# A change to a kernel

A Trainium2 kernel in Tile. Each change is traced through the code before it is run; then its result is given, and at the end why.

## The inputs

From the reference program:

~~~python
D_MODEL = 1024
BATCH = 1
SEQ = 256
DEPTH = 2
HEAD_DIM = 64
N_Q_HEADS = 8
N_KV_HEADS = 2
GQA_GROUP = N_Q_HEADS // N_KV_HEADS
ATTN_WIDTH = N_Q_HEADS * HEAD_DIM
KV_WIDTH = N_KV_HEADS * HEAD_DIM
QKV_COLS = ATTN_WIDTH + 2 * KV_WIDTH
CONV_WIDTH = D_MODEL - ATTN_WIDTH
IN_COLS = QKV_COLS + 3 * CONV_WIDTH
D_FF = 2752
BLOCK = 128
WINDOW = 128
N_BUCKETS = 32
MAX_DISTANCE = 128
GRID_W = 64
ROPE_THETA = 10000.0
SHORT_K = 3
HYENA_EMB = 33
HYENA_FILTER_WIDTH = 64
HYENA_MIN_DECAY = math.log(1e-2) / 0.3
HYENA_MAX_DECAY = math.log(1e-2) / 1.5
EPS = 1e-6
NEG_INF = -1e30
N_EVEN = (DEPTH + 1) // 2
N_ODD = DEPTH // 2
DEPTH_2 = 1
MEM_LEN = 256
LRU_WIDTH = 512
LRU_BLOCKS = 8
LRU_BLOCK = LRU_WIDTH // LRU_BLOCKS
CONV_WIDTH_2 = 4
LRU_C = 8.0
MLA_HEADS = 8
QK_NOPE = 64
QK_ROPE = 32
QK_HEAD = QK_NOPE + QK_ROPE
V_DIM = 64
Q_LORA = 256
KV_LORA = 128
MLA_WIDTH = MLA_HEADS * V_DIM
Q_BLOCK = 128
MIX_WIDTH = LRU_WIDTH + MLA_WIDTH
OFF_Y = LRU_WIDTH
MEM_HEADS = 4
def setup_inputs(seed=0):
    out = dict(first_inputs(seed))
    for name, value in second_inputs(seed + 1).items():
        if name != "x":
            out[name + "_2"] = value
    return out
def setup_inputs(seed=0):
    import zlib
    import numpy as np
    out = dict(_drawn_inputs(seed))
    spreads = {}
    factors = {'rel_table': 3.23,
     'norm_g': 3.282,
     'a_qk_g': 8.0,
     'a_sink': 8.0,
     'b_conv_b': 7.248,
     'c_qk_g': 8.0,
     'd_conv_b': 4.168,
     'd_f_b1': 4.389,
     'd_f_b2': 4.673,
     'd_f_b3': 3.906,
     'd_f_freq': 7.364,
     'lru_b_a_2': 64.0,
     'lru_b_i_2': 64.0,
     'q_a_norm_2': 2.679,
     'mla_q_norm_2': 3.827,
     'mla_k_norm_2': 2.885,
     'mem_attn_norm_2': 8.0,
     'mem_norm_2': 8.0,
     'mem_q_norm_2': 8.0,
     'mem_k_norm_2': 8.0,
     'ffn_conv_b_2': 64.0,
     'lru_conv_b_2': 3.65,
     'lru_out_norm_2': 4.334,
     'mla_out_norm_2': 4.944,
     'ffn_norm_2': 8.0}
    for name, (base, spread) in spreads.items():
        noise = np.random.default_rng([zlib.crc32(name.encode()), seed]).standard_normal(out[name].shape)
        drawn = base * np.exp(spread * noise) if base else spread * noise
        out[name] = __import__('jax').numpy.asarray(drawn.astype(out[name].dtype))
    for name, factor in factors.items():
        out[name] = (out[name] * factor).astype(out[name].dtype)
    return out
~~~

## The kernel

This version passes the check below. Parts that the changes do not touch are left out, as marked.

~~~python
import math
from contextlib import ExitStack
import numpy as np
import concourse.bass as bass
import concourse.bacc as bacc
import concourse.tile as tile
from concourse import mybir
from concourse.bass_utils import run_bass_kernel_spmd
F32 = mybir.dt.float32
F32R = mybir.dt.float32r
I32 = mybir.dt.int32
AF = mybir.ActivationFunctionType
ALU = mybir.AluOpType
AX = mybir.AxisListType.X
PSUM = bass.MemoryType.PSUM
DRAM = bass.MemoryType.DRAM
P = 128
T = 256
# ... lines 19 to 25 left out
VECS = [
# ... lines 27 to 29 left out
    ("ffn_norm", 8), ("lru_conv_w", 32), ("lru_conv_b", 8), ("lru_b_a", 8), ("lru_b_i", 8),
# ... lines 31 to 41 left out
MATS = ["ident", "ones", "rotm", "rotc"]
def _shape_constants():
# ... lines 44 to 46 left out
    mats["ident"][i, i] = 1
# ... lines 48 to 54 left out
            mats["rotm"][m + 16, m] = -1
        else:
            mats["rotm"][m - 16, m] = 1
    sel6 = np.zeros((8, 6, P), f32)
    for h in range(8):
# ... lines 60 to 68 stand in the diff
    row, col = (t // 64).astype(f32), (t % 64).astype(f32)
    half = 32
    inv = (f32(10000.0) ** (-np.arange(0, half, 2, dtype=f32) / f32(half))).astype(f32)
    ang = np.concatenate([row[:, None] * inv, col[:, None] * inv], axis=1)
    rope = np.stack([np.cos(ang.astype(np.float64)), np.sin(ang.astype(np.float64))]).astype(f32)
    rope = np.tile(rope.transpose(2, 0, 1), (4, 1, 1)).reshape(P, 2 * T)
# ... lines 75 to 79 left out
    onehot = np.zeros((33, 512), f32)
    for j in range(512):
        onehot[bucket[j] if n[j] <= 128 else 32, j] = 1
    onehot[:, 511] = 0
    onehot[32, 511] = 1
    L = T
    tt = np.linspace(0.0, 1.0, L, dtype=f32)[:, None]
# ... lines 87 to 89 left out
    z = np.concatenate([tt, np.cos(fw).astype(f32), -np.sin(fw).astype(f32)], axis=1)
    zT = np.ascontiguousarray(z.T)
    deltas = np.abs(np.linspace(math.log(1e-2) / 0.3, math.log(1e-2) / 1.5, 512, dtype=f32))
    decay = np.exp((-tt * deltas).astype(np.float64)).astype(f32)
# ... lines 94 to 98 left out
    full = np.concatenate([Fr, Fi], axis=1)
# ... lines 100 to 102 left out
    Gr = wgt[:, None] * np.cos(th[:256].T)
    Gi = -wgt[:, None] * np.sin(th[:256].T)
    Gi[0] = np.cos(np.pi * np.arange(256)) / 512
    G = np.concatenate([Gr, Gi], axis=0)
    def tiles(a):
# ... lines 108 to 114 stand in the diff
PE_GROUPS = (2,)
M_SECS = [1, 0, 2, 4, 3, 5, 7, 6, 8]
def _pack(inp):
    f32 = np.float32
    out = {}
    def slabs(w):
        k, n = w.shape
        return w.reshape(k // P, P, n // P, P).transpose(2, 1, 0, 3).reshape(n // P, P, k // P * P)
    def stream(blocks):
        blocks = np.stack(blocks)
        pad = -len(blocks) % 8
        if pad:
            blocks = np.concatenate([blocks, np.zeros((pad, P, P), f32)])
        return blocks.reshape(-1, 8, P, P).transpose(0, 2, 1, 3).reshape(-1, P, 1024)
    def nk_stream(w):
        k, n = w.shape
        kp = -(-k // P) * P
        if kp != k:
            w = np.concatenate([w, w[2 * k - kp:]])
        b = w.reshape(kp // P, P, n // P, P).transpose(2, 0, 1, 3).reshape(-1, P, P)
        return stream(list(b))
    def pairs(a, b):
        return np.stack([a, b], axis=1).reshape(-1, P, 1024)
    def ffn(w1, w3, w2):
        a, b = slabs(w1[:, :2688]), slabs(w3[:, :2688])
        tail = slabs(np.concatenate([w1[:, 2688:], w3[:, 2688:]], axis=1))
        return [pairs(a, b), tail, nk_stream(w2)]
    hq = np.concatenate([np.r_[j * 64:(j + 1) * 64, (j + 4) * 64:(j + 5) * 64] for j in range(4)])
    eo = np.r_[0:64:2, 1:64:2]
    hq_eo = np.concatenate([np.r_[j * 64 + eo, (j + 4) * 64 + eo] for j in range(4)])
# ... lines 145 to 148 left out
    for l in range(2):
        ws += ffn(f1[l, 0], f3[l, 0], f2[l, 0])
        wi = w_in[l]
        if l == 0:
            ws.append(slabs(np.concatenate([wi[:, 512:640], wi[:, :512][:, hq], wi[:, 640:768]], axis=1)))
            u = slabs(wi[:, 768:])
            ws.append(u.reshape(3, 4, P, 1024)[[1, 2, 0]].transpose(1, 0, 2, 3).reshape(12, P, 1024))
        else:
            ws.append(slabs(np.concatenate(
                [wi[:, 512:640][:, k_eo], wi[:, :512][:, hq_eo], wi[:, 640:768]], axis=1)))
            u = slabs(wi[:, 768:]).reshape(3, 4, P, 1024)
# ... lines 160 to 162 left out
        ws.append(slabs(np.concatenate([wo[:512][hq], wo[512:]], axis=0)))
        ws += ffn(f1[l, 1], f3[l, 1], f2[l, 1])
    wi = inp["w_in_2"][0]
    ws.append(slabs(np.concatenate([wi[:, 1024:1408]] + [wi[:, 1408:1440]] * 4, axis=1)))
    ws.append(slabs(wi[:, :512]))
    uq = inp["w_uq_2"][0].reshape(256, 8, 96)
    uq = np.concatenate([uq[:, :, :64].reshape(256, 512),
                         uq[:, [0, 2, 1, 3, 4, 6, 5, 7], 64:].reshape(256, 256)], axis=1)
    ukv = inp["w_ukv_2"][0].reshape(128, 8, 128)
    ukv = np.concatenate([ukv[:, :, :64].reshape(128, 512), ukv[:, :, 64:].reshape(128, 512)], axis=1)
    bl = list(ukv.reshape(P, 8, P).transpose(1, 0, 2))
    bl += list(uq.reshape(2, P, 6, P).transpose(2, 0, 1, 3).reshape(12, P, P))
# ... lines 175 to 178 left out
    ws.append(mkv[:, 512:].reshape(4, 2, P, 512).transpose(0, 2, 1, 3).reshape(4, P, 1024))
    wo = inp["w_out_2"][0]
    ws.append(slabs(np.concatenate([wo[512:], wo[:512]], axis=0)))
# ... lines 182 to 186 left out
    out["wst"] = np.concatenate(ws)
    ms = []
    for l in range(2):
        m = np.ascontiguousarray(inp["w_mod"][l].T).reshape(9, 8, P, 1024)
        m = m[M_SECS].reshape(18, 4, P, 1024)
        if l == 0:
            for g in PE_GROUPS:
                o = M_SECS[g // 2] * D + g % 2 * 512
                m[g] = inp["w_mod"][0][:, o:o + 512].reshape(4, 2, P, 512).transpose(0, 2, 1, 3).reshape(4, P, 1024)
        ms.append(m.reshape(72, P, 1024))
    out["mst"] = np.concatenate(ms)
    def cols(a):
        return np.ascontiguousarray(a.reshape(-1, P).T)
    def rep(a):
        return np.tile(a.reshape(-1), P // a.size).reshape(P, 1)
# ... lines 202 to 207 left out
    v = {
        "norm_g": cols(inp["norm_g"]), "c": cols(inp["c"]), "b_mod": cols(inp["b_mod"]),
        "a_qg": rep(inp["a_qk_g"][0, 0]), "a_kg": rep(inp["a_qk_g"][0, 1]),
        "c_qg": rep(inp["c_qk_g"][0, 0][eo]), "c_kg": rep(inp["c_qk_g"][0, 1][eo]),
        "b_conv_w": cols(inp["b_conv_w"][0]), "b_conv_b": cols(inp["b_conv_b"][0]),
        "d_conv_w": cols(inp["d_conv_w"][0]), "d_conv_b": cols(inp["d_conv_b"][0]),
        "d_skip": cols(inp["d_skip"][0]),
        "f_b": pad(np.stack([inp["d_f_b1"][0], inp["d_f_b2"][0], inp["d_f_b3"][0]], axis=1)),
        "f_freq": pad(inp["d_f_freq"][0][:, None]),
# ... lines 217 to 223 stand in the diff
        "lru_out_norm": cols(inp["lru_out_norm_2"]), "mla_out_norm": cols(inp["mla_out_norm_2"]),
        "mem_qn": cols(inp["mem_q_norm_2"]), "mem_kn": cols(inp["mem_k_norm_2"]),
        "ffn_conv_w": cols(inp["ffn_conv_w_2"][0]), "ffn_conv_b": cols(inp["ffn_conv_b_2"][0]),
        "inv2": rep(inv2),
    }
    out["vec"] = np.concatenate([v[n] for n, _ in VECS], axis=1)
    def xt(a):
        return np.ascontiguousarray(a.reshape(T, 8, P).transpose(2, 1, 0).reshape(P, 8 * T))
    out["x"] = xt(inp["x"])
    out["mem"] = xt(inp["mem_2"])
    out["c"] = np.ascontiguousarray(inp["c"].reshape(1, D))
    out["pos"] = np.ascontiguousarray(inp["positions_2"].reshape(1, T))
    sk = inp["a_sink"][0].reshape(2, 4).T
    out["sink"] = np.ascontiguousarray(np.repeat(sk[:, :, None], 2, axis=2).reshape(1, 16))
# ... lines 238 to 240 left out
    for gi, nm in enumerate(("lru_w_a_2", "lru_w_i_2")):
        w = inp[nm][0]
        for b in range(8):
            o = (b % 2) * 64
            g[o:o + 64, b // 2, :, gi, o:o + 64] = w[:, b].transpose(1, 0, 2)
    out["lruw"] = g.reshape(P, -1)
    out.update(_shape_constants())
    small = np.zeros((64, 448), f32)
    small[:33, :T] = out.pop("zT")
# ... lines 250 to 253 left out
BASE = dict(P_MLA=-0.25, P_LRU=0.0, P_PAIR=0.0, P_MEMK=0.0, URG=0.2, AHEAD=1, LPEN=0.3, MPEN=0.6, RPEN=-0.1, DEBT=0.3)
# ... lines 255 to 271 left out
class Job:
    def __init__(self, gen, t, pen):
        self.gen, self.t, self.pen = gen, t, pen
# ... lines 275 to 277 left out
class Sched:
# ... lines 279 to 283 left out
    def spawn(self, gen, pen=0.0):
        j = Job(gen, self.cur.t if self.cur else 0.0, pen)
# ... lines 286 to 325 left out
    def put(self, ring, *tiles):
        ring.free += [(self.cur.t, b) for b in tiles]
        while ring.waiting and len(ring.free) >= ring.waiting[0][1]:
            j, n = ring.waiting.pop(0)
            self.pull(j, self.take(j, ring, n))
    def charge(self, e, cost, early=0.0, cols=0.0):
# ... lines 332 to 351 left out
    def run(self, main):
        while main.end.t is None:
            best = None
            for j in self.ready:
                hop = 0.0 if j.eng is None or (j.eng == j.want == "pe") else self.SAME if j.eng == j.want else self.CROSS
                pen = (j.pen() if callable(j.pen) else j.pen) + j.shift + j.shifts[j.want]
# ... lines 358 to 366 left out
class Engine:
    def __init__(self, sched, name, eng):
        self.sched, self.name, self.eng = sched, name, eng
    def __getattr__(self, op):
        f = getattr(self.eng, op)
        def call(*args, **kw):
# ... lines 373 to 379 left out
            early, cols = 0.0, 0.0
            if self.name == "pe":
                if args[1].dtype == F32R:
                    c, cols = max(0.107, n / 2400) + 0.0026, n
                else:
                    c, cols = max(4 * n / 2400, 0.216), 4 * n
# ... lines 386 to 401 left out
def _body(tc, ins, out, ctx, dbg=None):
# ... lines 403 to 406 left out
    spawn, fire, put = S.spawn, S.fire, S.put
# ... lines 408 to 410 left out
    const = ctx.enter_context(tc.tile_pool(name="const", bufs=1))
# ... lines 412 to 414 left out
    def tl(pool, shape, dt=F32, phase=0):
        uid[0] += 1
        n = 1
        for d in shape[1:]:
            n *= d
        full = -(-(n + phase) // 32) * 32
        if full == n or n == 20 or pool is psp or pool is dram:
            return pool.tile(shape, dt, tag=f"u{uid[0]}", name=f"u{uid[0]}")
        t = pool.tile([shape[0], full], dt, tag=f"u{uid[0]}", name=f"u{uid[0]}")[:, phase:phase + n]
        if len(shape) > 2:
            names = "abcd"[:len(shape) - 1]
            t = t.rearrange(f"p ({' '.join(names)}) -> p {' '.join(names)}", **dict(zip(names, shape[1:])))
        return t
    def moving(pool, n, cols=T):
# ... lines 429 to 436 left out
    xh, xl = moving(const, 8, T + 2), moving(const, 8, T + 2)
# ... lines 438 to 444 left out
    sc = ring(const, 12, [P, T])
    sm = ring(const, 24, [P, 20])
    mmr = ring(psp, 3, [P, 512])
    chb = ring(psp, 5, [P, 512])
    def V(name, i=0, n=1):
        o = VOFF[name][0] + i
        return vec0[:, o:o + n] if o < NVEC0 else vec1[:, o - NVEC0:o - NVEC0 + n]
    ident, ones = mat0[:, :P], mat0[:, P:]
# ... lines 453 to 455 left out
    def tok(t):
        return slice(t * P, (t + 1) * P)
    def halves(b):
        return b.rearrange("p (a b) -> p a b", a=2)
# ... lines 460 to 553 left out
    def tune(name):
        return TUNE.get((S.stage, name), BASE[name])
# ... lines 556 to 560 left out
        pe.matmul(ps, h, mh, start=first, stop=False)
        pe.matmul(ps, h, ml, start=False, stop=False)
        pe.matmul(ps, lo, mh, start=False, stop=last)
# ... lines 564 to 570 left out
    def slab_mms(n, mh, ml, cols, done, kev, parts=(range(7), (7,)), dst=None, pen=None):
        s = 0
        while s < n:
            g = min(n, 3) if s == 0 else 1
            held = []
            for pi, part in enumerate(parts):
                for j in range(g):
                    if pi == 0:
                        ps, = yield mmr, 1
                        w = yield from take()
                        held.append((ps, w))
                    ps, w = held[j]
                    for k in part:
                        yield kev[k]
                        yield "pe"
                        if dst is None:
                            first, last, o = pi == 0 and k == part[0], pi == len(parts) - 1 and k == part[-1], 0
                        else:
                            first, last, o = k == part[0], k == part[-1], dst[pi]
                        mm3(ps[:, o:o + cols], w, k, mh[:, k, :cols], ml[:, k, :cols], first, last)
                    if pi == len(parts) - 1:
                        put(hlr, w)
                        spawn(done(s + j, ps), pen(s + j) if pen else 0.0)
            s += g
    def block_mms(outs, mh, ml, done, kev, pen=0.0, both=None):
# ... lines 596 to 615 left out
        for tt in range(2):
# ... lines 617 to 622 left out
        for tt in range(2):
# ... lines 624 to 635 left out
    def rsqrt(r, s, width, tiles, after=None, urgent=True):
# ... lines 637 to 641 left out
        pen, job.pen = job.pen, tune("RPEN") if urgent else 0.0
# ... lines 643 to 659 left out
        job.pen = pen
# ... lines 661 to 664 left out
        for tt, c in enumerate((c0, c1)):
# ... lines 666 to 669 left out
    class Norm:
# ... lines 671 to 732 left out
        def feed(self, k, src, pen=0.0):
            spawn(self.scale(k, src), pen)
            spawn(self.square(src), pen)
        def kev(self, shift=None):
            return [self.need(k) for k in range(8)]
# ... lines 738 to 766 left out
    def gain_vec(name, rows=True):
        n = Norm(V(name, 0, 8), xh, xl)
        n.rows = rows
# ... lines 770 to 798 left out
    def ffn(l, i, nm, nxt):
        with tc.tile_pool(name=f"ffn{l}{i}", bufs=1) as sp:
            gh, gl = moving(sp, 22), moving(sp, 21)
            kev = [Event() for _ in range(22)]
            st = {j: Event() for j in range(21)}
            sl = {}
            def done(s, ps):
# ... lines 806 to 835 left out
                else:
# ... lines 837 to 842 left out
                    yield from split(gh[:, j], gl[:, j], t, kev[j])
# ... lines 844 to 848 left out
            yield from slab_mms(43, xh, xl, T + 2, done, nm.kev())
            gate = yield from gate_mod(l, 2 * i, 0.5)
            nx = yield from nxt()
            yield from block_mms([(n, range(22)) for n in range(8)], gh, gl,
                                 lambda n, ps: residual(n, ps, gate, nx), kev, both=21)
        return nx
    def v_transpose(src, dst):
        b, = yield chb, 1
        ps = halves(b)
        yield "pe"
        for kt in range(2):
            pe.transpose(ps[:, kt, :P], src[:, tok(kt)], ident)
        yield "act"
        act.activation(dst, ps[:, :, :P], AF.Copy)
        put(chb, b)
    def weigh(pr, prs, pts, vn, o0, flip=False):
# ... lines 865 to 867 left out
        for e in range(2):
            ps = halves(bs[e])
            yield "pe"
            for qt in range(2):
                for kt in range(2):
                    pe.transpose(ps[:, kt, tok(qt)], p4[:, e, qt, tok(kt)], ident)
        put(prs, pr)
        for e in range(2):
            ps = halves(bs[e])
            yield "act"
            if flip:
                for qt in range(2):
                    act.activation(pt[e][:, :, tok(qt)], ps[:, :, tok(qt)][:, :, ::-1], AF.Copy)
            else:
                act.activation(pt[e], ps, AF.Copy)
# ... lines 883 to 891 left out
    def attend(scores, scol, prs, pts, vn, o0, ev=None):
# ... lines 893 to 895 left out
        yield from scores([halves(b) for b in bs])
        tm = yield sm, 3
        mx, nm, den = (t[:, :4].rearrange("p (e q) -> p e q", e=2) for t in tm)
        for e in range(2):
            yield "dve"
            dve.tensor_reduce(mx[:, e], halves(bs[e]), AX, ALU.max)
# ... lines 902 to 906 left out
        for e in range(2):
            yield "act"
            for q in range(2):
                act.activation(p4[:, e, q], halves(bs[e])[:, q], AF.Exp, scale=scol[:, e, q:q + 1],
                               bias=nm[:, e, q:q + 1], accum_out=den[:, e, q:q + 1])
# ... lines 912 to 920 left out
    def head_roots(r, sqs, sels, width, nm=None, rest=None):
# ... lines 922 to 926 left out
        for tt in range(2):
            for i, (sq, sel) in enumerate(zip(sqs, sels)):
                pe.matmul(b[:, tt * n:(tt + 1) * n], sq[:, tok(tt)], sel, start=(i == 0), stop=(i == len(sqs) - 1))
        if rest is not None:
            for tt in range(2):
                pe.matmul(b[:, 2 * n + tt:2 * n + tt + 1], rest[0][:, tok(tt)], rest[1], start=True, stop=True)
# ... lines 933 to 942 left out
    def scaled_roots(r, b, n, width, nm, rest):
        tv, t2 = yield sm, 2
        yield "dve"
        dve.tensor_tensor(t2[:, :2], nm.cols[:, :2], nm.cols[:, :2], ALU.mult)
# ... lines 947 to 952 left out
        put(sm, t2)
        yield from rsqrt(r[:, :2 * n], tv[:, :2 * n], width, sm, (sm, tv))
    def head_rows(b, r, heads):
        w = P // len(heads[0])
        yield "pe"
# ... lines 958 to 971 stand in the diff
            kev = [Event() for _ in range(8)]
            tq = [tl(sp, [P, T]) for _ in range(4)]
            qf = [tl(sp, [P, T]) for _ in range(4)]
            kk = tl(sp, [P, T])
            b6 = tl(sp, [P, 6])
            g2 = tl(sp, [P, 1])
# ... lines 978 to 985 stand in the diff
            nc.gpsimd.dma_start(gt, bass.AP(fscr.tensor, fscr.offset, [[1, P], [512, 8], [1, 384]]))
            for _, z in zp.free:
                nc.vector.memset(z[:, 0:T + 2:T + 1], 0.0)
            k_ev, v_ev = Event(), Event()
            sq_ev = [Event() for _ in range(4)]
# ... lines 991 to 993 left out
            def pair(j):
# ... lines 995 to 998 left out
                for qt in range(2):
                    yield "pe"
                    for e in range(2):
                        r = slice(64 * e, 64 * e + 64)
                        pe.matmul(halves(bs[e])[:, qt], qf[j][r, tok(qt)], kk[r], start=True, stop=True)
                tm = yield sm, 4
                mx, nm_, den, es = (t[:, :4].rearrange("p (e q) -> p e q", e=2) for t in tm)
                for e in range(2):
                    yield "dve"
                    for qt in range(2):
                        c0 = P if qt == 0 else 0
                        dve.tensor_tensor_reduce(
                            out=p4[:, e, qt], in0=halves(bs[e])[:, qt], in1=gt[:, j + 4 * e, c0:c0 + T], scale=0.125,
# ... lines 1012 to 1019 left out
                for e in range(2):
                    for qt in range(2):
                        act.activation(p4[:, e, qt], p4[:, e, qt], AF.Exp, bias=nm_[:, e, qt:qt + 1],
# ... lines 1023 to 1032 left out
                yield from split(mh[:, j], ml[:, j], ob[:, :T], kev[j])
                put(chb, ob)
            def queries():
                sqs = []
                for j in range(4):
                    yield sq_ev[j]
# ... lines 1039 to 1051 stand in the diff
                                                 b[:, tok(qt)], ALU.add, ALU.mult)
                    put(chb, b)
                    yield from pair(j)
# ... lines 1055 to 1061 stand in the diff
                    sq, = yield sc, 1
                    yield "act"
                    act.activation(sq, kk, AF.Square, bias=b6[:, 0:1])
                    r, = yield sm, 1
                    yield from head_roots(r, [sq], [rowsel(0)[:, 0:2]], 64)
                    b, = yield chb, 1
                    yield from head_rows(b, r, [(0, 1), (2, 3)])
                    put(sm, r)
                    yield "dve"
                    dve.tensor_tensor(g2, V("a_qg"), V("a_kg"), ALU.mult)
# ... lines 1072 to 1075 left out
                elif s < 5:
# ... lines 1077 to 1080 left out
                    act.activation(sq, tq[j], AF.Square, bias=b6[:, s:s + 1])
                    st["sq", j] = sq
                    fire(sq_ev[j])
                elif s == 5:
# ... lines 1085 to 1087 left out
                    act.activation(t, t, AF.Identity, bias=b6[:, 5:6])
# ... lines 1089 to 1091 left out
                else:
# ... lines 1093 to 1097 left out
                    if w == 0:
                        yield "act"
                        act.activation(t, t, AF.Identity, bias=b)
# ... lines 1101 to 1104 left out
                    if w == 1:
# ... lines 1106 to 1112 left out
                        act.activation(t, z[:, 0:T], AF.Identity, scale=V("b_conv_w", ct), bias=V("b_conv_b", ct))
                        for tap in (1, 2):
                            yield "dve"
                            dve.scalar_tensor_tensor(t, z[:, tap:tap + T], V("b_conv_w", 4 * tap + ct), t,
# ... lines 1117 to 1128 left out
                    yield from split(mh[:, 4 + ct], ml[:, 4 + ct], c, kev[4 + ct])
# ... lines 1130 to 1133 left out
            yield from slab_mms(18, xh, xl, T + 2, done, nm.kev())
            gate = yield from gate_mod(0, 1, 1.0)
            nx = yield from nxt()
            yield from slab_mms(8, mh, ml, T, lambda n, ps: residual(n, ps, gate, nx), kev,
                                parts=((4, 5, 6, 7, 0, 1, 2), (3,)))
            yield q.end
        return nx
    def mixer_cd(nm, nxt):
        with tc.tile_pool(name="cd", bufs=1) as sp:
            mh, ml = moving(sp, 8), moving(sp, 8)
            kev = [Event() for _ in range(8)]
# ... lines 1145 to 1147 left out
            rope = tl(sp, [P, 2, T])
# ... lines 1149 to 1157 left out
            nc.gpsimd.dma_start(rope, ins["rope"])
            nc.gpsimd.dma_start(dft, ins["dftf"])
            nc.gpsimd.dma_start(dg, ins["dftg"])
# ... lines 1161 to 1168 left out
            def rotations():
                yield "dve"
                dve.tensor_scalar(rotg[0], rotc, V("c_qg"), None, ALU.mult)
                dve.tensor_scalar(rotg[1], rotc, V("c_kg"), None, ALU.mult)
                fire(rot_ev)
            def turn(t, b, g, rg):
                sq, = yield sc, 1
                yield "act"
                act.activation(sq, t, AF.Square, bias=b)
# ... lines 1178 to 1322 left out
            yield from slab_mms(18, xh, xl, T + 2, done, nm.kev())
            gate = yield from gate_mod(1, 1, 1.0)
            nx = yield from nxt()
            yield from slab_mms(8, mh, ml, T, lambda n, ps: residual(n, ps, gate, nx), kev,
                                parts=((0, 1, 2, 3), (4, 5, 6), (7,)))
# ... lines 1328 to 1352 left out
    def hyena_spectrum(sp, small, fw4, dec, df, small_ev, big_ev):
        zT = small[:33, :T]
# ... lines 1355 to 1358 left out
        hcur = zT
# ... lines 1360 to 1362 left out
        dve.tensor_scalar(fb[:64, :3], V("f_b", 0, 3)[:64], V("f_freq")[:64], None, ALU.mult)
        for i in range(3):
# ... lines 1365 to 1369 left out
            act.activation(h, b[:64, :T], AF.Identity, scale=V("f_freq")[:64], bias=fb[:64, i:i + 1])
# ... lines 1371 to 1381 left out
        for tt in range(2):
            for half in range(2):
                b, = yield chb, 1
                yield "pe"
                pe.matmul(b, hcur[:, tok(tt)], w4[:, half], start=True, stop=True)
                yield "dve"
                dve.tensor_tensor(kf[:, half, tt], b, dec[:, tt], ALU.mult)
                put(chb, b)
            if tt == 0:
# ... lines 1391 to 1396 left out
        sums = spawn(tap_sums(kf, sq))
        for m in range(4):
            b, = yield chb, 1
            for tt in range(2):
                yield "pe"
                pe.matmul(b, df[:, tt, tok(m)], kf[:, m // 2, tt], start=(tt == 0), stop=(tt == 1))
            yield "act"
            act.activation(kspec[:, m], b, AF.Copy)
# ... lines 1405 to 1407 left out
        for tt in range(2):
            pe.matmul(b[:1], df[:, tt, T:T + 1], kf[:, 0, tt], start=(tt == 0), stop=(tt == 1))
        yield "act"
        act.activation(kspec[:, 4], kspec[:, 0], AF.Copy)
        act.activation(kspec[0:1, 4], b[:1], AF.Copy)
# ... lines 1413 to 1416 left out
    def tap_sums(kf, sq):
        for i in range(4):
            half, tt = divmod(i, 2)
            yield "act"
            act.activation(sq[min(i, 1)], kf[:, half, tt], AF.Square)
# ... lines 1422 to 1426 left out
        for ct in range(4):
            pe.matmul(b[:, ct:ct + 1], sq[0][:, tok(ct)], ones[:, 0:1], start=True, stop=True)
        yield from rsqrt(kgain, b[:, :4], 2.0, sm, (chb, b))
    def hybrid_mixer(nm, nxt, mem, memk, memv):
        mh, ml = mem.h, mem.lo
        with tc.tile_pool(name="hyb", bufs=1) as sp:
            kr = tl(sp, [P, T])
            prs, pts = Ring([]), ring(sp, 3, [P, 2, T])
            q6 = [tl(sp, [P, T]) for _ in range(6)]
            k6 = [tl(sp, [P, T]) for _ in range(6)]
            vn = tl(sp, [P, 2, 512])
# ... lines 1438 to 1445 stand in the diff
            ig = tl(sp, [P, 8, T])
            gy = [tl(sp, [P, T]) for _ in range(4)]
            latents = tc.tile_pool(name="latents", bufs=1)
            lp = latents.__enter__()
            cq = [tl(lp, [P, T]) for _ in range(3)]
            cnh, cnl = moving(lp, 3), moving(lp, 3)
            nc.gpsimd.dma_start(lw, ins["lruw"][:, 0:1024])
# ... lines 1453 to 1461 left out
            n_mla = Norm(V("mla_out_norm", 0, 4), mh[:, 0:4], ml[:, 0:4], 512)
            n_q, n_kv = (Norm(V("q_a_norm", 0, 2), cnh[:, 0:2], cnl[:, 0:2], 256),
                         Norm(V("kv_a_norm"), cnh[:, 2:3], cnl[:, 2:3], 128))
            n_lru.uses, n_mla.uses = 4, 8
            n_q.rows = n_kv.rows = False
            def kv_free():
                st["kvn"] = st.get("kvn", 0) + 1
                if st["kvn"] == 2:
                    put(sm, n_kv.cols)
# ... lines 1471 to 1482 left out
            def rope_key():
# ... lines 1484 to 1489 left out
                dve.tensor_scalar(kr, kr, V("mla_kr"), None, ALU.mult)
                yield from swing(kr, kr)
                fire(E("kr"))
            def key_roots():
# ... lines 1494 to 1499 left out
                yield from head_roots(r, sqs, [rowsel(t) for t in range(4)], 96, n_kv, (st.pop("sqr"), hot))
                r2, = yield sc, 1
                yield "dve"
                r4 = r2[:, :32].rearrange("p (t v h) -> p v t h", t=2, v=2)
                dve.tensor_tensor(r4[:, 0], by_token(r, 8), spread_heads(n_kv.cols, 8), ALU.mult)
# ... lines 1505 to 1518 stand in the diff
                    fire(E("k", i))
# ... lines 1520 to 1526 stand in the diff
                    yield E("qsq", t)
                    sqs.append(st.pop(("sq", "q", t)))
                r, = yield sm, 1
                yield from head_roots(r, sqs, [rowsel(t) for t in range(6)], 96, n_q)
                yield "dve"
                dve.scalar_tensor_tensor(by_token(scol, 8), by_token(r, 8), 96 ** -0.5, spread_heads(n_q.cols, 8),
                                         ALU.mult, ALU.mult)
                put(sm, r, n_q.cols)
                fire(E("scol"))
            def pair(t):
# ... lines 1537 to 1539 left out
                def scores(pss):
                    for qt in range(2):
                        yield "pe"
                        for e in range(2):
                            a = slice(64 * e, 64 * e + 64)
                            pe.matmul(pss[e][:, qt], q6[t][a, tok(qt)], k6[t][a], start=True, stop=False)
                        yield "pe"
                        for e in range(2):
                            b0 = 64 * e + 32 * (t % 2)
                            b = slice(b0, b0 + 32)
                            pe.matmul(pss[e][:, qt], q6[r][b, tok(qt)], k6[r][b], start=False, stop=True,
                                      tile_position=(b0, 0))
# ... lines 1552 to 1554 left out
                act.activation(q6[t], ob[:, :T], AF.Copy)
# ... lines 1556 to 1558 left out
            def latent(n, ps):
# ... lines 1560 to 1566 left out
                dve.tensor_scalar(dst, ps[:, :T], V("mla_kn") if n < 4 else V("mla_qn") if t < 4 else V("mla_qr"),
# ... lines 1568 to 1573 left out
            def gate(b, c, d):
                ct = 2 * b + c
                i = ct * 2 + d
                for k in range(4):
                    o = (0 if d == 0 else 3) + k
                    w = V("lru_conv_w", d * 16 + k * 4 + ct)
                    if k == 0:
                        yield "act"
                        act.activation(xc[:, i], xr[:, ct, o:o + T], AF.Identity, scale=w, bias=V("lru_conv_b", d * 4 + ct))
                    else:
                        yield "dve"
                        dve.scalar_tensor_tensor(xc[:, i], xr[:, ct, o:o + T], w, xc[:, i], ALU.mult, ALU.add)
# ... lines 1586 to 1600 stand in the diff
                yield "act"
                act.activation(xc[:, i], rg[:, i], AF.Tanh, scale=hlam[:, d * 4 + ct:d * 4 + ct + 1])
                st["ng"] = st.get("ng", 0) + 1
                if st["ng"] == 8:
                    fire(E("gates"))
            def recur():
                yield E("gates")
                yield "act"
                act.activation(xc, xc, AF.Sqrt, scale=-0.25)
                fire(E("mult"))
            def scan(ct):
                yield E("mult")
                for d in range(2):
                    i = ct * 2 + d
                    yield "act"
                    act.activation(rg[:, i], rg[:, i], AF.Exp, scale=clam[:, d * 4 + ct:d * 4 + ct + 1])
                    yield "dve"
                    dve.scalar_tensor_tensor(xc[:, i], rg[:, i], 1.0, xc[:, i], ALU.add, ALU.mult)
                    yield "dve"
                    dve.tensor_tensor(ig[:, i], ig[:, i], xc[:, i], ALU.mult)
                    s = slice(None) if d == 0 else slice(None, None, -1)
                    yield "dve"
                    dve.tensor_tensor_scan(xc[:, i][:, s], rg[:, i][:, s], ig[:, i][:, s], 0.0, ALU.mult, ALU.add)
                yield "dve"
                dve.tensor_tensor(rg[:, 2 * ct], xc[:, 2 * ct], xc[:, 2 * ct + 1], ALU.add)
                yield E("gelu", ct)
                yield "dve"
                dve.tensor_tensor(rg[:, 2 * ct], rg[:, 2 * ct], gy[ct], ALU.mult)
                o = rg[:, 2 * ct]
# ... lines 1630 to 1632 left out
                dve.scalar_tensor_tensor(o, o, V("lru_out_norm", ct), n_lru.rstd, ALU.mult, ALU.mult)
                n_lru.use()
                yield E("mem_done")
                yield from split(mh[:, 4 + ct], ml[:, 4 + ct], o, n_lru.need(ct))
            def gelu(t, ps):
# ... lines 1638 to 1648 left out
                fire(E("gelu", t))
            def done(s, ps):
                if s < 3:
                    yield from evict(nm, cq[s], None, ps)
                    if s < 2:
                        n_q.feed(s, cq[s], tune("P_MLA"))
                    else:
                        n_kv.feed(0, cq[s], tune("P_MLA"))
# ... lines 1657 to 1659 left out
                else:
# ... lines 1661 to 1666 left out
                    for d in range(2):
                        jobs.append(spawn(gate(ct // 2, ct % 2, d), tune("P_LRU")))
            def memory_key(s, ps):
# ... lines 1670 to 1677 left out
            def memory_keys():
# ... lines 1679 to 1683 left out
                for h in range(4):
                    sq = st.pop(("msq", h))
                    for tt in range(2):
                        c = 4 * tt + h
                        pe.matmul(b[:, c:c + 1], sq[:, tok(tt)], ones[:, 0:1], start=True, stop=True)
                    put(sc, sq)
                yield from scaled_roots(r, b, 4, 128, mem, False)
                yield "dve"
                dve.tensor_tensor(by_token(r, 4), by_token(r, 4), spread_heads(mem.cols, 4), ALU.mult)
                mem_free()
                for h in range(4):
                    b, = yield chb, 1
                    yield from head_rows(b, r, [(h,), (4 + h,)])
# ... lines 1697 to 1700 left out
            def mem_free():
                st["memn"] = st.get("memn", 0) + 1
                if st["memn"] == 2:
                    put(sm, mem.cols)
# ... lines 1705 to 1716 left out
            fire(E("lw", 0))
            jobs += [spawn(g, tune("P_MLA")) for g in (key_roots(), query_roots())]
            jobs += [spawn(recur(), tune("P_LRU")), spawn(memory_keys(), tune("P_MEMK"))]
            jobs += [spawn(pair(t), tune("P_PAIR")) for t in range(4)] + [spawn(scan(t), tune("P_LRU")) for t in range(4)]
            yield from slab_mms(8, xh, xl, T, done, nm.kev(), pen=lambda s: tune("P_MLA") if s < 4 else tune("P_LRU"))
            w = yield from take()
            yield n_kv.need(0)
            for n in range(4):
# ... lines 1725 to 1727 left out
                spawn(latent(n, ps), tune("P_MLA"))
# ... lines 1729 to 1731 left out
            jobs.append(spawn(rows_out(n_kv, bs, vn, E("v"), kv_free)))
            yield from block_mms([(n, [0, 1]) for n in range(8, 14)], cnh, cnl, latent, [n_q.need(0), n_q.need(1)], tune("P_MLA"))
            for e in (n_q.cols_done, n_kv.cols_done):
                yield e
            latents.__exit__(None, None, None)
# ... lines 1737 to 1744 stand in the diff
                for k in (2 * i, 2 * i + 1):
                    yield mem.need(k)
                    yield from mm3_rows(bs, w, 512 * (k % 2), mh, ml, k, k == 0, k == 7)
                put(hlr, w)
            jobs.append(spawn(rows_out(mem, bs, memv, E("mv"), mem_free)))
            fire(E("mem_done"))
            nx = yield from nxt()
            kev = [n_mla.need(k) for k in range(4)] + [n_lru.need(k) for k in range(4)]
            yield from slab_mms(8, mh, ml, T, mixed, kev, parts=((4, 5, 6, 7), (0, 1, 2, 3)), dst=(T, 0))
# ... lines 1754 to 1757 left out
    def memory_attention(nm, nxt, memk, memv):
        with tc.tile_pool(name="mema", bufs=1) as sp:
# ... lines 1760 to 1762 left out
            kev = [Event() for _ in range(4)]
            scale = 128 ** -0.5
            def done(h, ps):
                q = q4[h]
                yield "act"
                act.activation(q, ps[:, :T], AF.Copy)
# ... lines 1769 to 1777 left out
                ps = halves(b)
                yield "pe"
                for qt in range(2):
                    pe.matmul(ps[:, qt], q[:, tok(qt)], memk[:, h], start=True, stop=True)
# ... lines 1782 to 1788 left out
                for e in range(2):
                    act.activation(p2[:, e], ps[:, e], AF.Exp, scale=r[:, e:e + 1], bias=ng[:, e:e + 1],
# ... lines 1791 to 1800 left out
                for qt in range(2):
                    for kt in range(2):
                        pe.transpose(halves(b)[:, kt, tok(qt)], p2[:, qt, tok(kt)], ident)
                put(prs, pr)
                yield "act"
                act.activation(pt, halves(b), AF.Copy)
# ... lines 1807 to 1809 left out
                for kt in range(2):
                    pe.matmul(b[:, :T], memv[:, kt, tok(h)], pt[:, kt], start=(kt == 0), stop=(kt == 1))
                put(pts, pt)
                yield from split(oh[:, h], ol[:, h], b[:, :T], kev[h])
                put(chb, b)
            def square(h):
# ... lines 1816 to 1819 left out
                for tt in range(2):
                    c = 2 * tt + h % 2
                    pe.matmul(rb[h // 2][:, c:c + 1], sq[:, tok(tt)], ones[:, 0:1], start=True, stop=True)
                put(sc, sq)
                fire(sq_ev[h])
            def roots(i):
# ... lines 1826 to 1831 left out
                dve.scalar_tensor_tensor(by_token(rr[i], 2), by_token(rr[i], 2), scale, spread_heads(nm.cols, 2),
# ... lines 1833 to 1839 left out
            yield from slab_mms(4, xh, xl, T, done, nm.kev())
            nx = yield from nxt()
            yield from block_mms([(n, range(4)) for n in range(8)], oh, ol,
                                 lambda n, ps: residual(n, ps, None, nx), kev)
            put(sm, nm.cols)
        return nx
    def ffn2(nm):
        with tc.tile_pool(name="ffn2", bufs=1) as sp:
# ... lines 1848 to 1851 left out
            kev = [Event() for _ in range(22)]
# ... lines 1853 to 1962 left out
    def main():
# ... lines 1964 to 2017 left out
        nm = yield from mixer_ab(nm, lambda: gain_mod(0, 2))
        yield from dump("x_0_1")
        nm = yield from ffn(0, 1, nm, lambda: gain_mod(1, 0))
        yield from dump("x_0_2")
        nm = yield from ffn(1, 0, nm, lambda: gain_mod(1, 1))
        yield from dump("x_1_0")
        nm = yield from mixer_cd(nm, lambda: gain_mod(1, 2))
# ... lines 2025 to 2027 left out
        mem = Norm(V("mem_norm", 0, 8), moving(mp, 8), moving(mp, 8))
        mem.rows = False
# ... lines 2030 to 2036 left out
        with tc.tile_pool(name="mem", bufs=1) as sp:
# ... lines 2038 to 2060 left out
def _build(arrays, dbg_outs=None):
    nc = bacc.Bacc("TRN2", target_bir_lowering=False, num_devices=1)
    ins = {}
    for name, a in arrays.items():
        ins[name] = nc.dram_tensor(name, a.shape, mybir.dt.from_np(a.dtype), kind="ExternalInput").ap()
# ... lines 2066 to 2076 left out
    inp = {k: np.asarray(v) for k, v in inputs.items()}
# ... lines 2078 to 2082 left out
~~~

## The check

Each version is built for the chip and then run in the instruction-level simulator with its race detector on. The run must end, and the outputs must be finite and agree with the reference within bounds. A version can fail by a data race, a semaphore race, a deadlock, NaN or inf, wrong values, a read of memory that it has not written, or a refusal by the build. The simulator fills memory that was never written with NaN and refuses most reads of bytes that still belong to an earlier tile. Tile gives a tile its slot at its first write; tiles of one tag take their slots in the order in which the code first writes them, while other ready work may be reordered; a deadlock over slots is found when the kernel is built.

## Change 1, to the kernel above

~~~diff
--- before.py
+++ after.py
@@ -60,9 +60,6 @@
         sel6[h, h // 2, 64 * (h % 2):64 * (h % 2) + 64] = 1
         g = (0, 2, 1, 3).index(h % 4)
         sel6[h, 4 + h // 4, 32 * g:32 * g + 32] = 1
-    sel16 = np.concatenate([sel6, np.zeros_like(sel6)])
-    sel16[8:, 4:] = sel16[:8, 4:]
-    sel16[:8, 4:] = 0
     rowsel = sel6.transpose(2, 1, 0).reshape(P, 48)
     mat = np.concatenate([mats[n] for n in MATS] + [rowsel], axis=1)
     t = np.arange(T)
@@ -108,7 +105,7 @@
         return np.ascontiguousarray(
             a.reshape(-1, P, a.shape[1]).transpose(1, 0, 2).reshape(P, -1).astype(f32))
     return {
-        "mat": mat, "sel6": sel16.reshape(16, -1), "rope": rope, "onehot": onehot, "zT": zT,
+        "mat": mat, "rope": rope, "onehot": onehot, "zT": zT,
         "decay": tiles(decay),
         "dftf": tiles(fwd), "dftg": tiles(G),
     }
@@ -217,7 +214,7 @@
         "attn_norm": cols(inp["attn_norm_2"]), "mem_attn_norm": cols(inp["mem_attn_norm_2"]),
         "mem_norm": cols(inp["mem_norm_2"]), "ffn_norm": cols(inp["ffn_norm_2"]),
         "lru_conv_w": cols(inp["lru_conv_w_2"][0]), "lru_conv_b": cols(inp["lru_conv_b_2"][0]),
-        "lru_b_a": cols(inp["lru_b_a_2"][0]), "lru_b_i": cols(inp["lru_b_i_2"][0]),
+        "lru_b_a": cols(inp["lru_b_a_2"][0]), "lru_b_i": np.roll(cols(inp["lru_b_i_2"][0]), 64, axis=0),
         "lru_lambda": cols(inp["lru_lambda_2"][0]),
         "q_a_norm": cols(inp["q_a_norm_2"]), "kv_a_norm": cols(inp["kv_a_norm_2"]),
         "mla_qn": rep(qn[:64]), "mla_qr": rep(qn[64:]), "mla_kn": rep(kn[:64]), "mla_kr": rep(kn[64:]),
@@ -958,14 +955,6 @@
         for tt in range(2):
             for e, c in enumerate(heads[tt]):
                 pe.matmul(b[w * e:w * e + w, tok(tt)], r[:, c:c + 1].to_broadcast([P, w]), ident, start=True, stop=True)
-    def roots_to_rows(t, r, n=8):
-        b, = yield chb, 1
-        yield "pe"
-        for tt in range(2):
-            pe.transpose(b[:n, tok(tt)], r[:, tt * n:(tt + 1) * n], ident)
-        yield "act"
-        act.activation(t[:n], b[:n, :T], AF.Copy)
-        put(chb, b)
     def mixer_ab(nm, nxt):
         with tc.tile_pool(name="ab", bufs=1) as sp:
             mh, ml = moving(sp, 8), moving(sp, 8)
@@ -978,8 +967,6 @@
             vn = tl(sp, [P, 2, P])
             gt = tl(sp, [P, 8, 384])
             snk = tl(sp, [P, 4, 2, 2])
-            sel = tl(sp, [8, 4 * P])
-            nc.gpsimd.dma_start(sel, ins["sel6"][:8, :4 * P])
             zp = ring(sp, 2, [P, T + 2])
             prs, pts = ring(sp, 2, [P, 4 * T]), ring(sp, 4, [P, 2, T])
             nc.gpsimd.dma_start(snk, bass.AP(ins["sink"].tensor, ins["sink"].offset, [[0, P], [1, 16]]))
@@ -1039,13 +1026,9 @@
                     sqs.append(st.pop(("sq", j)))
                 r, = yield sm, 1
                 yield from head_roots(r, sqs, [rowsel(j) for j in range(4)], 64)
-                rows, = yield sc, 1
-                yield from roots_to_rows(rows, r)
-                put(sm, r)
                 def turn(j):
                     b, = yield chb, 1
-                    yield "pe"
-                    pe.matmul(b[:, :T], sel[:, tok(j)], rows[:8], start=True, stop=True)
+                    yield from head_rows(b, r, [(8 * tt + 2 * j, 8 * tt + 2 * j + 1) for tt in range(2)])
                     yield "dve"
                     for qt in range(2):
                         dve.scalar_tensor_tensor(qf[j][:, tok(qt)][:, ::-1], tq[j][:, tok(qt)], b6[:, 1 + j:2 + j],
@@ -1055,7 +1038,7 @@
                 jobs = [spawn(turn(j)) for j in range(4)]
                 for j in jobs:
                     yield j.end
-                put(sc, rows)
+                put(sm, r)
             def done(s, ps):
                 if s == 0:
                     yield from evict(nm, kk, b6[:, 0:1], ps)
@@ -1438,8 +1421,6 @@
             xr = tl(sp, [P, 4, T + 6])
             sh = tl(sp, [P, 17])
             scol, hot = sh[:, :16], sh[:, 16:17]
-            sel = tl(sp, [16, 6 * P])
-            nc.gpsimd.dma_start(sel, ins["sel6"])
             lw = tl(sp, [P, 2, 2, 2, P])
             xc = tl(sp, [P, 8, T])
             rg = tl(sp, [P, 8, T])
@@ -1505,14 +1486,11 @@
                 dve.tensor_copy(r4[:, 1], by_token(r, 8))
                 put(sm, r)
                 kv_free()
-                rows, = yield sc, 1
-                yield from roots_to_rows(rows, r2, 16)
-                put(sc, r2)
                 yield E("kr")
                 def scale(i):
                     b, = yield chb, 1
-                    yield "pe"
-                    pe.matmul(b[:, :T], sel[:, tok(i)], rows[:16], start=True, stop=True)
+                    heads = (2 * i, 2 * i + 1) if i < 4 else [8 + 4 * (i - 4) + h for h in (0, 2, 1, 3)]
+                    yield from head_rows(b, r2, [[16 * tt + h for h in heads] for tt in range(2)])
                     yield "dve"
                     dve.tensor_tensor(k6[i], k6[i] if i < 4 else kr, b[:, :T], ALU.mult)
                     put(chb, b)
@@ -1520,7 +1498,7 @@
                 jobs = [spawn(scale(i), tune("P_MLA")) for i in (4, 0, 1, 5, 2, 3)]
                 for j in jobs:
                     yield j.end
-                put(sc, rows)
+                put(sc, r2)
             def query_roots():
                 sqs = []
                 for t in range(6):
@@ -1586,15 +1564,21 @@
                 yield E("lw", b)
                 bk, = yield chb, 1
                 yield "pe"
-                for gi in range(2):
-                    pe.matmul(halves(bk)[:, gi], lw[:, c, d, gi], xc[:, i], start=True, stop=True)
+                for e in range(2):
+                    r = slice(64 * e, 64 * e + 64)
+                    for gi in range(2):
+                        q = 64 * (e ^ gi)
+                        pe.matmul(halves(bk)[q:q + 64, gi], lw[r, c, d, gi, r], xc[r, i], start=True, stop=True,
+                                  tile_position=(64 * e, q))
                 st["lwn", b] = st.get(("lwn", b), 0) + 1
                 if st["lwn", b] == 4 and b == 0:
                     nc.gpsimd.dma_start(lw, ins["lruw"][:, 1024:2048])
                     fire(E("lw", 1), S.cur.t + 4.0)
                 yield "act"
                 act.activation(rg[:, i], halves(bk)[:, 0], AF.Sigmoid, bias=V("lru_b_a", d * 4 + ct))
-                act.activation(ig[:, i], halves(bk)[:, 1], AF.Sigmoid, bias=V("lru_b_i", d * 4 + ct))
+                for e in range(2):
+                    r, q = slice(64 * e, 64 * e + 64), slice(64 - 64 * e, 128 - 64 * e)
+                    act.activation(ig[r, i], halves(bk)[q, 1], AF.Sigmoid, bias=V("lru_b_i", d * 4 + ct)[q])
                 put(chb, bk)
                 yield "dve"
                 dve.tensor_tensor(ig[:, i], ig[:, i], xc[:, i], ALU.mult)
@@ -1737,8 +1721,8 @@
             probs = tc.tile_pool(name="probs", bufs=1)
             pp = probs.__enter__()
             put(prs, *[tl(pp, [P, 4 * T]) for _ in range(2)])
-            yield from slab_mms(4, xh, xl, T, gelu, nm.kev(), pen=lambda s: tune("P_LRU"))
-            yield from slab_mms(4, mh, ml, T, memory_key, mem.kev())
+            yield from slab_mms(4, xh, xl, T, gelu, nm.kev(), parts=(range(8),), pen=lambda s: tune("P_LRU"))
+            yield from slab_mms(4, mh, ml, T, memory_key, mem.kev(), parts=(range(8),))
             bs = yield mmr, 2
             for i in range(4):
                 w = yield from take()
~~~

### Trace

1. The hunks, in order.
- H1, H2: the `sel16` constant and the `"sel6"` input are dropped; `sel6` still feeds `rowsel`.
- H3: `lru_b_i` columns are rolled by 64 partitions.
- H4: `roots_to_rows` is removed (one `chb` bank, transposes, an ACT copy).
- H5: `sel` tile and its DMA leave `mixer_ab`.
- H6, H7: `turn(j)` fills bank `b` through `head_rows` from `r`; `put(sm, r)` moves behind the jobs.
- H8: `sel` tile and its DMA leave `hybrid_mixer`.
- H9, H10: `scale(i)` uses `head_rows` on `r2`; `put(sc, r2)` moves behind the jobs.
- H11: the two gate matmuls become four 64×64 tiles in bank `bk`; the `ig` sigmoid is split into two with crossed partitions.
- H12: two `slab_mms` calls get `parts=(range(8),)`.

2. H1, H2, H5, H8. Does anything still read `ins["sel6"]` or `sel`? The two DMAs and the two matmuls that named them are all removed. The tiles were written only by those DMAs, and the only waits lost are those of the removed matmuls. No other printed line names them.

3. H6 indices. `head_roots` writes `b[:, tt * n:(tt + 1) * n]` with n = 8, so column 8·tt + h of `r` holds head h for token tile tt. The old `sel[:, tok(j)]` was `sel6[h, j, :]`, set at `h // 2 == j` on columns 64·(h%2) onward: head 2j on partitions 0-63, head 2j+1 on 64-127. New heads: j=0 gives (0,1),(8,9); j=2 gives (4,5),(12,13); j=3 gives (6,7),(14,15). With w = 128/2 = 64, `head_rows` puts `r[m, c]` into `b[64e:64e+64, tt*128+m]`. The values match, and the largest column, 15, lies in the 16 that `rsqrt(r[:, :2 * n], ...)` covers.

4. H6 PSUM. Each `head_rows` matmul has K = 128 from partition 0, so all share one row tile, and differ by column tile (0 or 64). Each has `start=True, stop=True` and nothing accumulates, so a later first-matmul clears only written-bits. Together the four cover partitions 0-127 × columns 0-255, which is what `b[:, tok(qt)]` reads.

5. H7 ring use. `r` stays out of `sm` until all four `turn` jobs end, and these include `pair(j)`, which takes `yield sm, 4`. Four pairs take 16, plus `r` makes 17 of 24; the other holders are partly left out. One `sc` tile fewer is held. `put(sm, r)` after `yield j.end` comes after the last `head_rows` read.

6. H9 indices. `r4 = r2[:, :32].rearrange("p (t v h) -> p v t h", t=2, v=2)` gives column 16t + 8v + h. Old `sel16` rows 0-7 (v=0) served i<4 and rows 8-15 (v=1) served i≥4. For i=0: columns 0,1 and 16,17; i=3: 6,7 and 22,23. For i=4: heads 8+(0,2,1,3) = 8,10,9,11, and for i=5: 12,14,13,15, up to 31 at tt=1. In `sel6`, `g = (0, 2, 1, 3).index(h % 4)` places h%4 = 0,2,1,3 at groups 0,1,2,3, the same order. Columns 0-31 are all written by the `tensor_tensor` on `r4[:, 0]` and the copy to `r4[:, 1]`.

7. H9 with w = 32. Outputs start at partitions 0, 32, 64, 96, all legal column tile positions by the Trainium skill, "TensorE: Matmul & The Clock Gate", Part 3. These calls give no `tile_position`; the printed lines do not show how the builder derives one for 96. `r2` is held as long as `rows` was, so the `sc` count does not rise.

8. H11 values. `lruw` is block-diagonal: `g[o:o + 64, b // 2, :, gi, o:o + 64]`, so `lw[r, c, d, gi, r]` is exactly the non-zero block. The four matmuls:
- e=0, gi=0: row tile 0, q=0, partitions 0-63, columns 0-255.
- e=0, gi=1: row tile 0, q=64, partitions 64-127, columns 256-511.
- e=1, gi=0: row tile 64, q=64, partitions 64-127, columns 0-255.
- e=1, gi=1: row tile 64, q=0, partitions 0-63, columns 256-511.
Half 0 is in natural order for `rg`. Half 1 is swapped: channels 0-63 sit on partitions 64-127. The sigmoid for e=0 reads q = 64:128 and writes `ig[0:64]`; its bias is rolled partition 64+p, which holds original channel p. For e=1 it reads 0:64 with bias original 64+p and writes `ig[64:128]`. The arithmetic agrees, and the `tile_position` values match operand and output start partitions.

9. H11 banks. `bk` comes from `chb = ring(psp, 5, [P, 512])`: 512 fp32 = 2 KiB, one bank. Do two row tiles write the same bank × quadrant? Matmul 1 (row tile 0) writes quadrants 0-1, and matmul 4 (row tile 64) writes quadrants 0-1 of the same bank. Matmul 2 (row tile 0) and matmul 3 (row tile 64), issued back to back, both write quadrants 2-3. The columns differ, but the Trainium skill, "PSUM — Partial Sum Buffer", states that different row tiles may not access one bank at the same time, that software must synchronise them, that a different address in the same bank × quadrant still collides, and that two TensorE writes from different row tiles into one bank × quadrant raised the collision error.

10. Does anything order matmul 2 before matmul 3? All four follow a single `yield "pe"` with no other engine between. They write disjoint regions of `bk`, and Tile gives two TensorE instructions queue order only. Matmuls start and end in program order, yet ones on different row groups run concurrently, starting a few nanoseconds apart, so queue order does not separate the writes. The passing `pair` scores, which also use row tiles 64·e, write `halves(bs[e])`, a separate bank per e; H11 lacks that separation. The conflict stands, on every one of the eight `gate` calls.

11. H11 readers. The three sigmoids are all on ScalarE and wait for TensorE through the tile dependency on `bk`; `put(chb, bk)` follows them. The VectorE product on `ig[:, i]` depends on both half writes. On an activation whose input and output start at different partitions the Trainium skill does not say.

12. H12. With one part, `first` is k=0 and `last` is k=7 at pi=0; for s=0, g=3 takes three `mmr` banks in turn (the ring has 3), each spawning `done` straight after its eight steps; s=3 takes one. Each bank gets one complete accumulation group, and `put(hlr, w)` happens once per slab.

13. Weighing. Indices and values in H3, H6, H9, H11 and H12 agree with the old code. Open points are the builder's handling of the partition-96 output and the crossed activation, neither shown to fail by a printed line. The fault that the code does show is step 9-10: unsynchronised writes from row tiles 0 and 64 into one PSUM bank and quadrant, present on every schedule at the first `gate`. The forecast is a PSUM bank conflict reported as a data race.

Verdict before the run: it fails with a data race (chance of passing: 22 in 100).

### Result

The version failed with a data race.

~~~text
PsumBankConflict: PSUM bank conflict (core 0): PE WRITE(u70_132) and the earlier PE WRITE(u70_132) both use PSUM bank 5, partitions 64-95, and nothing orders them: the earlier instruction is PE instruction #7925 and engine PE is only synchronized with PE instructions through #7884. PSUM collision: two Tensor Engine matmuls from different row tiles (stationary operands at SBUF partitions 0 and 64, tiling mode 64x64) write the same PSUM bank quadrant (partitions 64-127 and 64-127) without ordering. The PE array runs different row tiles of one tiling mode concurrently; on trn2 this is NRT error 1004 (PSUM_COLLISION) at 4 or more fp32 columns per matmul and silently wrong sums at 1-2 columns.
Prior Instruction I-11180 :  PE Matmult out=[dt.float32@u70_132_set+33024:[[512, 64], [1, 256]]] in=[dt.float32@u179_10887_set:[[2048, 64], [1, 256]], dt.float32@u178_10886_set+128:[[1024, 64], [1, 64]]] start_tensor_calc=True stop_tensor_calc=True tile_size=(64, 64) tile_position=(0, 64) 
Current Instruction I-11181 :  PE Matmult out=[dt.float32@u70_132_set+32768:[[512, 64], [1, 256]]] in=[dt.float32@u179_10887_set+131072:[[2048, 64], [1, 256]], dt.float32@u178_10886_set+65600:[[1024, 64], [1, 64]]] start_tensor_calc=True stop_tensor_calc=True tile_size=(64, 64) tile_position=(64, 64) 
~~~

## Trying a fix

Steps 9 and 10 found it. I-11180 (position (0, 64), offset 33024, `gi` 1) is matmul 2; I-11181 (position (64, 64), offset 32768, `gi` 0) is matmul 3, both in `u70_132`. Matmuls 1 and 4 clash alike. Each row tile needs its own bank.

~~~diff
--- before.py
+++ after.py
@@ -1563,5 +1563,5 @@
                         dve.scalar_tensor_tensor(xc[:, i], xr[:, ct, o:o + T], w, xc[:, i], ALU.mult, ALU.add)
                 yield E("lw", b)
-                bk, = yield chb, 1
+                bks = yield chb, 2
                 yield "pe"
                 for e in range(2):
@@ -1569,5 +1569,5 @@
                     for gi in range(2):
                         q = 64 * (e ^ gi)
-                        pe.matmul(halves(bk)[q:q + 64, gi], lw[r, c, d, gi, r], xc[r, i], start=True, stop=True,
+                        pe.matmul(halves(bks[e])[q:q + 64, gi], lw[r, c, d, gi, r], xc[r, i], start=True, stop=True,
                                   tile_position=(64 * e, q))
                 st["lwn", b] = st.get(("lwn", b), 0) + 1
@@ -1576,9 +1576,9 @@
                     fire(E("lw", 1), S.cur.t + 4.0)
                 yield "act"
-                act.activation(rg[:, i], halves(bk)[:, 0], AF.Sigmoid, bias=V("lru_b_a", d * 4 + ct))
                 for e in range(2):
                     r, q = slice(64 * e, 64 * e + 64), slice(64 - 64 * e, 128 - 64 * e)
-                    act.activation(ig[r, i], halves(bk)[q, 1], AF.Sigmoid, bias=V("lru_b_i", d * 4 + ct)[q])
-                put(chb, bk)
+                    act.activation(rg[r, i], halves(bks[e])[r, 0], AF.Sigmoid, bias=V("lru_b_a", d * 4 + ct)[r])
+                    act.activation(ig[r, i], halves(bks[e])[q, 1], AF.Sigmoid, bias=V("lru_b_i", d * 4 + ct)[q])
+                put(chb, *bks)
                 yield "dve"
                 dve.tensor_tensor(ig[:, i], ig[:, i], xc[:, i], ALU.mult)
~~~

Bank `bks[e]` now takes only row tile 64·e, and the four sigmoids read exactly the four written blocks, with matching biases. Each `gate` takes two of the five `chb` banks in one request while holding none, so it cannot hold one and wait for another, though a request for two can block smaller ones behind it. The crossed sigmoid and the 32-wide `head_rows` outputs were built but may not yet have been checked in simulation. A pass is likelier than not. Chance of passing: 82 in 100.

The patched version passed the check.

The run confirms that one bank per row tile clears the collision, and that the other hunks pass together with it; none was tested alone, and the patched version was not run on a chip. The patch cures the fault and keeps the four 64×64 tiles. It gives up one `chb` bank per `gate` call and splits the `rg` sigmoid in two. "Each row tile needs its own bank" is stricter than the rule that the message tests, which goes by bank × quadrant: with `q = 64 * e` for both `gi`, row tile 0 would write only quadrants 0-1 and row tile 64 only quadrants 2-3 of one bank. That variant was not run, and the AWS guide quoted on the PSUM page keeps concurrent row tiles out of one bank altogether.

## Why change 1 failed

The deciding rule stands in the message and on the PSUM page that step 9 cites: two TensorE writes from different row tiles of one tiling mode into one bank × quadrant collide. At 256 columns that page gives error 1004, so a chip would be harmed too. Before the change each gate matmul spanned all 128 rows from partition 0, so both belonged to one row tile and queue order was enough.

The trace in hindsight. Steps 9 and 10 decided it, and they hold. Step 3 quoted `rsqrt(r[:, :2 * n], ...)`, which is printed only in `scaled_roots`; that function reads `nm.cols`, and the `head_roots` call in `mixer_ab` passes no `nm`, so the lines that fill `r` there are left out. Step 5 rested on left-out holders of `sm`, and step 7 on the builder's unprinted tile position for partition 96. The patched version keeps `head_rows` with w = 32, the late `put(sm, r)`, the crossed `ig` sigmoids and `parts=(range(8),)`, so those doubts are closed for the check only. The conflict of matmuls 1 and 4 on partitions 0-63 was not reported, and the patched version does not have it.

To carry over. When a matmul is split into row tiles, list bank and 32-partition quadrant for each piece: two pieces from different row tiles of one tiling mode in one bank × quadrant can collide even on disjoint columns unless a wait or an explicit drain orders them, and TensorE queue order does not separate them.
